# A change to a kernel

A Trainium2 kernel in raw Bass. Each change is traced through the code before it is run; then its result is given, and at the end why.

## The inputs

From the reference program:

~~~python
D_MODEL = 1024
BATCH = 1
SEQ = 256
DEPTH = 2
CHUNK = 64
D_PLE = 256
N_EVEN = (DEPTH + 1) // 2
N_ODD = DEPTH // 2
D_FF = 2816
A_HEADS = 8
A_KV_HEADS = 2
A_GROUP = A_HEADS // A_KV_HEADS
A_HEAD_DIM = 64
A_WIDTH = A_HEADS * A_HEAD_DIM
A_KV_WIDTH = A_KV_HEADS * A_HEAD_DIM
A_WINDOW = 128
A_PREV_CHUNKS = A_WINDOW // CHUNK
B_WIDTH = 512
B_BLOCKS = 8
B_BLOCK = B_WIDTH // B_BLOCKS
B_CONV = 4
RG_C = 8.0
AB_PROJ = A_WIDTH + 2 * A_KV_WIDTH + 2 * B_WIDTH
C_HEADS = 8
C_HEAD_DIM = 128
C_WIDTH = C_HEADS * C_HEAD_DIM
C_CONV = 4
C_PROJ = 4 * C_WIDTH + 2 * C_HEADS
DN_ALPHA = (2.0 * DEPTH) ** 0.25
DN_BETA = (8.0 * DEPTH) ** -0.25
LN_EPS = 1e-5
NORM_EPS = 1e-6
NEG = -1e30
GRID_W = 64
CTX_LEN = 256
HEAD_DIM = 64
A_GROUP_2 = A_HEADS // A_KV_HEADS
B_HEADS = 8
NA_ROWS = 8
NA_COLS = 16
Q_BLOCK = 128
ROPE_THETA = 10000.0
MLA_HEADS = 16
MLA_Q_LORA = 768
MLA_KV_LORA = 256
MLA_NOPE_DIM = 64
MLA_ROPE_DIM = 32
MLA_V_DIM = 64
CONV_WIDTH = 3
N_MOD = 6
EPS = 1e-6
def setup_inputs(seed=0):
    out = dict(first_inputs(seed))
    for name, value in second_inputs(seed + 1).items():
        if name != "x":
            out[name + "_2"] = value
    return out
def setup_inputs(seed=0):
    import zlib
    import numpy as np
    out = dict(_drawn_inputs(seed))
    spreads = {}
    factors = {'ple_bg': 8.0,
     'a_sinks': 8.0,
     'b_conv_b': 5.25,
     'b_ba': 8.0,
     'b_bx': 8.0,
     'c_norm_g': 8.0,
     'ctx_2': 5.83,
     'l0_q_gain_2': 8.0,
     'l0_k_gain_2': 8.0,
     'l0_rpb_2': 27.446,
     'l0_ln1_b_2': 2.795,
     'l0_conv_b_2': 8.0,
     'l0_ln2_b_2': 2.795,
     'l1_cq_gain_2': 8.0,
     'l1_ckv_gain_2': 8.0,
     'l1_w_uq_2': 5.629,
     'l1_ln1_b_2': 2.929,
     'l1_conv_b_2': 36.611,
     'l1_ln2_b_2': 2.867}
    for name, (base, spread) in spreads.items():
        noise = np.random.default_rng([zlib.crc32(name.encode()), seed]).standard_normal(out[name].shape)
        drawn = base * np.exp(spread * noise) if base else spread * noise
        out[name] = jnp.asarray(drawn.astype(out[name].dtype))
    for name, factor in factors.items():
        out[name] = (out[name] * factor).astype(out[name].dtype)
    return out
~~~

## The kernel

This version passes the check below. Parts that the changes do not touch are left out, as marked.

~~~python
from contextlib import ExitStack
import numpy as np
import concourse.bass as bass
from concourse import mybir
F32 = mybir.dt.float32
F32R = mybir.dt.float32r
ACT = mybir.ActivationFunctionType
ALU = mybir.AluOpType
AX = mybir.AxisListType
P = 128
D = 1024
KC = D // P
T = 256
F = 2816
NT = F // P
NPAIR = NT // 2
CH = 64
SLOT = 2048
# ... lines 19 to 52 left out
N_PCOL = _n
# ... lines 54 to 62 left out
RING = 5
# ... lines 64 to 79 left out
LOADS = []
# ... lines 81 to 84 left out
TILES = []
# ... lines 86 to 177 left out
NB = 6
# ... lines 179 to 195 left out
LN_GB = {name: (f"ln_g{k // 3}{k % 3}", f"ln_b{k // 3}{k % 3}") for k, name in enumerate(LN_TO_PARTS[0:6])}
# ... lines 197 to 209 left out
        self.sem, self.names, self.done = sem, list(names), 0
# ... lines 211 to 218 left out
def build_program(nc, wstream, params, consts, xin, cin, pin, wab, crow, out):
    with ExitStack() as top:
        pe, act, dve, pool, sp = nc.tensor, nc.scalar, nc.vector, nc.gpsimd, nc.sync
        sem = lambda name: top.enter_context(nc.semaphore(name))
# ... lines 223 to 239 left out
        X, H = put("X", [2, KC, T], over=("XH", 0)), put("H", [2, KC, T], over=("XH", 16384))
        xc = put("xc", [2, KC, 2, T], F32R, ("XH", 0))
        xc_whole = put("xc_whole", [2, KC, 2, T], over=("XH", 0))
        Z = put("Z", [2, KC, T])
        big = put("big", [17408])
        wh = put("wh", [NB, KC, P], F32R, ("big", 0))
        wl = put("wl", [NB, KC, P], F32R, ("big", 24576))
# ... lines 247 to 252 left out
        PV = put("PV", [N_PCOL])
# ... lines 254 to 268 left out
        ps = top.enter_context(nc.psum_tensor("ps", [P, 8, 512], F32))
        def const(name):
            return CN[:, CCOL[name]:CCOL[name] + dict(CONSTS)[name]]
        def pcol(name, i=0, n=1):
            return PV[:, PCOL[name] + i:PCOL[name] + i + n]
        ident, mean, ones = const("ident"), const("mean"), const("ones")
        xs2, xo = (put(n, [KC, 2, T], F32R, ("XH", at)) for n, at in (("xs2", 16384), ("xo", 0)))
        flat = lambda buf, k: buf[:, 2 * k:2 * k + 2, :].rearrange("p a n -> p (a n)")
# ... lines 277 to 279 left out
        in_params, in_x0, in_consts, in_p, in_ctx, in_wab, out_done = (
            sem(n) for n in ("in_params", "in_x_first", "in_consts", "in_p", "in_ctx", "in_wab", "out_done"))
        in_x = [in_x0] + [sem(f"in_x_pair{q}") for q in (1, 2, 3)]
        slot_loaded = [sem(f"slot_loaded{i}") for i in range(RING)]
        high_part, low_part = sem("high_part_done"), sem("low_part_done")
        proj_done, raw_done = sem("proj_tile_done"), sem("raw_tile_done")
        gate_up_done, down_done = sem("gate_up_done"), sem("down_done")
# ... lines 287 to 293 stand in the diff
        z_scaled, z_done, x_done = sem("z_scaled"), sem("z_done"), sem("x_done")
        mean_done, centred, squared, var_done = (sem(n) for n in ("mean_done", "centred", "squared", "var_done"))
        ln_done, rstd_done, z_normed, eps_set = (sem(n) for n in ("ln_done", "rstd_done", "z_normed", "eps_set"))
        z_paired_pool = sem("z_paired_by_pool")
        z_paired, squares_paired, down_bank = sem("z_paired"), sem("squares_paired"), sem("down_bank_done")
# ... lines 299 to 314 left out
        signal = {"wl": low_part, "pj": proj_done, "gu": gate_up_done, "dn": down_done, "ada": ada_done,
# ... lines 316 to 324 left out
        def slot(n):
            return ring[:, n % RING, :]
        def loaded(n):
            return slot_loaded[n % RING], 16 * (n // RING + 1)
        def tile_of(i):
            n, down, half = TILES[i]
            if down:
                return slot(n).rearrange("p (j c m) -> p j c m", j=2, m=P)[:, half, :, :]
            return slot(n).rearrange("p (c m) -> p c m", c=KC)[:, :, half * P:(half + 1) * P]
# ... lines 334 to 362 stand in the diff
        def dve_xlow(name, src):
            k = 4 * XSPLITS.index(name)
            for q in range(4):
                c = slice(2 * q, 2 * q + 2)
                dve.wait_ge(x_high, k + q + 1)
                dve.tensor_tensor(xs[:, c, 1, :], src[:, c, :], xs[:, c, 0, :].bitcast(F32),
                                  ALU.subtract).then_inc(x_low, 1)
        def x_split(name):
            return x_low, 4 * (XSPLITS.index(name) + 1)
        def pe_tile(i, b, parts=None, x=xs):
            w = BUF[i]
            pe.wait_ge(low_part, i + 1)
            for c in range(KC):
                if parts is not None and c % 2 == 0:
                    pe.wait_ge(x_low, parts + c // 2 + 1)
                pe.matmul(row(b), wh[:, w, c, :], x[:, c, 0, :], start=(c == 0), stop=False)
                pe.matmul(row(b), wl[:, w, c, :], x[:, c, 0, :], start=False, stop=False)
                mm = pe.matmul(row(b), wh[:, w, c, :], x[:, c, 1, :], start=False, stop=(c == KC - 1))
            mm.then_inc(proj_done, 1)
        def pe_wait_high(parts, c, normed=None):
            if normed is not None and c % 2 == 0:
                pe.wait_ge(x_even, 4 * LN_TO_PARTS.index(normed) + c // 2 + 1)
            elif c % 2 == (normed is not None):
                pe.wait_ge(x_high, parts + c // 2 + 1)
        def pe_three_tiles(i, banks, parts, x=xs, normed=None, third=None):
            def with_high(k, c):
                w = BUF[i + k]
                pe.matmul(row(banks[k]), wh[:, w, c, :], x[:, c, 0, :], start=(c == 0), stop=False)
                pe.matmul(row(banks[k]), wl[:, w, c, :], x[:, c, 0, :], start=False, stop=False)
            def with_low(k, c):
                mm = pe.matmul(row(banks[k]), wh[:, BUF[i + k], c, :], x[:, c, 1, :], start=False, stop=(c == KC - 1))
                if c == KC - 1:
                    mm.then_inc(proj_done, 1)
            pe.wait_ge(low_part, i + 2)
# ... lines 397 to 400 left out
            pe.wait_ge(low_part, i + 3)
# ... lines 402 to 405 left out
            for c in range(KC):
                if c % 2 == 0:
                    pe.wait_ge(x_low, parts + c // 2 + 1)
# ... lines 409 to 412 left out
        def x_parts(name):
            return 4 * XSPLITS.index(name)
# ... lines 415 to 417 left out
        def act_cond(j):
            act.dma_start(cond[j][:, :], crow[:, j, :]).then_inc(in_cond[j], 16)
        def act_cond_silu(j, load):
            act.wait_ge(in_cond[j], 16 * load)
            act.activation(cond[j][:, :], cond[j][:, :], ACT.Silu).then_inc(cond_ready[j], 1)
# ... lines 423 to 426 left out
        def dve_ada_both(f, n):
# ... lines 428 to 432 left out
            if n % 2 == 0:
                dve.wait_ge(*loaded(ADA_AT[a]))
# ... lines 435 to 439 left out
        def dve_ada_x(k, u):
            a = 4 * len(ADA_PAIRS) + 2 * k + (u > 0)
            block = 16 + 3 * k + u
            if u == 1:
                dve.wait_ge(*loaded(ADA_AT[a]))
# ... lines 445 to 537 left out
        def dve_centre(name, q):
# ... lines 539 to 541 left out
            dve.tensor_tensor(z, z, spread(row(ln_banks(name)[0])), ALU.subtract).then_inc(centred, 1)
# ... lines 543 to 554 left out
        def dve_less_mean(name, q):
# ... lines 556 to 561 left out
            dve.tensor_tensor(z, z, spread(row(ln_banks(name)[0])), ALU.subtract).then_inc(less_mean, 1)
# ... lines 563 to 570 left out
        def dve_low_of_gained(name, q):
            dve.wait_ge(x_high, x_parts(X_AFTER[name]) + q + 1)
            dve.wait_ge(z_gained, 8 * LNS.index(name) + 2 * q + 2)
            for c in (2 * q, 2 * q + 1):
                low = dve.scalar_tensor_tensor(xs[:, c, 1, :], Z[:, 0, c, :], pcol(LN_GB[name][1], c),
                                               xs[:, c, 0, :].bitcast(F32), ALU.add, ALU.subtract)
            low.then_inc(x_low, 1)
        def dve_modulated_low(name, q):
# ... lines 579 to 584 left out
            dve.wait_ge(x_high, x_parts(X_AFTER[name]) + q + 1)
            dve.wait_ge(low_whole, 8 * k + 2 * q + 2)
            c = slice(2 * q, 2 * q + 2)
            dve.tensor_tensor(x_target(name, 1, c), x_whole(name, c), x_target(name, 0, c).bitcast(F32),
                              ALU.subtract).then_inc(x_low, 1)
        def dve_layer_norm(name, ahead=()):
# ... lines 591 to 609 left out
        def dve_moments(name):
# ... lines 611 to 614 left out
            dve.tensor_tensor(lnv[:, 0:T], row(ln_banks(name)[1]), rstd[:, 0:T], ALU.subtract).then_inc(var_ready, 1)
# ... lines 616 to 651 left out
        def act_x_high(name, c):
# ... lines 653 to 659 left out
            if c % 2:
                h.then_inc(x_high, 1)
# ... lines 662 to 689 left out
        def act_token_norm(name):
# ... lines 691 to 701 left out
            for c in range(KC):
# ... lines 703 to 706 left out
                h.then_inc(x_high if c % 2 else x_even, 1)
        def dve_token_norm(name):
# ... lines 709 to 718 left out
            def high_half(j):
                dve.tensor_scalar(tok_z[:, j, 2 * T:4 * T], ps[:, 2 * j + 1, :], tok_mv[:, j, 0:1], tok_rs[:, j, :],
                                  ALU.subtract, ALU.mult).then_inc(tok_high_half, 1)
# ... lines 722 to 731 left out
            for q in range(4):
                dve.wait_ge(x_high, x_parts(X_AFTER[name]) + q + 1)
# ... lines 734 to 738 left out
                dve.tensor_tensor(xs[:, c, 1, :], X[:, 0, c, :], xs[:, c, 0, :].bitcast(F32), ALU.subtract).then_inc(x_low, 1)
# ... lines 740 to 746 left out
        def act_scale(name, halves=slice(0, 1)):
            if name in X_AFTER.values():
                act.wait_ge(x_high, x_parts(name) + 4)
            act.activation(Z[:, halves, :, :], X[:, halves, :, :], ACT.Copy, scale=ALPHA).then_inc(z_scaled, 1)
        def act_residual_of_gained(name, c0, c1):
            act.wait_ge(*x_split(name))
            act.wait_ge(x_high, x_parts(name) + 4)
# ... lines 754 to 758 left out
        def act_residual(name, c0=0, c1=KC):
            n, j = LN_COLS.index(name[0:4]), ln_half(name)
            if name in X_AFTER:
                act.wait_ge(*x_split(X_AFTER[name]))
                act.wait_ge(x_high, x_parts(X_AFTER[name]) + 4)
            else:
                act.wait_ge(h_made, KC)
            for c in range(c0, c1):
                z = act.activation(Z[:, j, c, :], Z[:, j, c, :], ACT.Identity, scale=ln_res[:, n, 0, c:c + 1],
# ... lines 768 to 781 left out
        def pe_ffn(f, name, normed=None):
            i0, x = TILE0[name], xs2 if name == "ffn1_1" else xs
            def three(out, wi, x_hi, x_lo, c, start):
                w = BUF[wi]
                pe.matmul(out, wh[:, w, c, :], x_hi, start=start, stop=False, skip_group_check=True)
                pe.matmul(out, wl[:, w, c, :], x_hi, start=False, stop=False, skip_group_check=True)
                return pe.matmul(out, wh[:, w, c, :], x_lo, start=False, stop=True, skip_group_check=True)
            def gate_up(t, parts=range(2)):
                for k in parts:
                    pe.wait_ge(low_part, i0 + 3 * t + k + 1)
                    for c in range(KC):
# ... lines 793 to 809 stand in the diff
                    out, w = outs[k][0], BUF[i0 + outs[k][1]]
                    pe.matmul(out, wh[:, w, c, :], x[:, c, 0, :], start=(c == 0 and k != 1), stop=False,
                              skip_group_check=True)
                    pe.matmul(out, wl[:, w, c, :], x[:, c, 0, :], start=False, stop=False, skip_group_check=True)
                def with_low(k, c):
                    return pe.matmul(outs[k][0], wh[:, BUF[i0 + outs[k][1]], c, :], x[:, c, 1, :], start=False, stop=True,
                                     skip_group_check=True)
                pe.wait_ge(low_part, i0 + 2)
                for c in range(KC):
                    pe_wait_high(x_parts(name), c, normed)
                    with_high(0, c)
                    with_high(1, c)
                pe.wait_ge(low_part, i0 + 4)
                for c in range(KC):
                    with_high(2, c)
                for c in range(KC):
                    if c % 2 == 0:
                        pe.wait_ge(x_low, x_parts(name) + c // 2 + 1)
                    with_low(0, c)
                    mm = with_low(1, c)
                mm.then_inc(gate_up_done, 1)
                for c in range(KC):
                    with_low(2, c)
            def residual_of_tokens():
# ... lines 834 to 837 left out
                r = Z if f in (1, 3) else X
# ... lines 839 to 842 left out
            def down_of_tokens(t):
                i = i0 + 3 * t + 2
                pe.wait_ge(low_part, i + 1)
# ... lines 846 to 850 left out
                for j in range(2):
                    h_hi, h_lo = hh[:, t % 2, j * P:(j + 1) * P], hl[:, t % 2, j * P:(j + 1) * P]
                    for h in range(2):
                        out = ps[:, 2 * j + h, :]
                        w_hi, w_lo = (w[:, BUF[i], 4 * h:4 * h + 4, :].rearrange("p c m -> p (c m)") for w in (wh, wl))
# ... lines 856 to 861 left out
            def down_of_features(t):
                pe.wait_ge(low_part, i0 + 3 * t + 3)
                pe.wait_ge(hidden_low, NT * f + t + 1)
                for o in range(KC):
                    mm = three(ps[:, o // 2, (o % 2) * T:(o % 2 + 1) * T], i0 + 3 * t + 2, hh[:, t % 2, :],
                               hl[:, t % 2, :], o, start=(t == 0 and o % 2 == 0))
                    if t == NT - 1 and o in (1, 3, 5):
                        mm.then_inc(down_bank, 1)
                mm.then_inc(down_done, 1)
            down = down_of_tokens if f < 4 else down_of_features
            if f:
# ... lines 873 to 880 stand in the diff
                down(t - 1)
            down(NT - 1)
        def act_ffn(f, name, src, conv=None, ahead=0, after=(), late=()):
            i0 = TILE0[name]
            if f:
                act.wait_ge(gate_up_done, NT * f)
            else:
                for q in range(4):
# ... lines 889 to 901 stand in the diff
                act.wait_ge(gate_up_done, n + 1)
                if conv is None:
                    act.activation(sg[:, k, :], gate, ACT.Silu).then_inc(silu_done, 1)
                else:
                    v = NT * (f - 4) + t
                    act.activation(cg[:, k, :], gate, ACT.Identity, scale=pcol(f"l{conv}_cw", NT + t),
                                   bias=pcol(f"l{conv}_cb", t)).then_inc(conv_mid, 1)
                    act.wait_ge(conv_side, 2 * v + 2)
                    act.activation(sg[:, k, :], cg[:, k, :], ACT.Silu).then_inc(silu_done, 1)
                act.wait_ge(hidden_done, n + 1)
                act.activation(hh[:, t % 2, :], hT[:, k, :], ACT.Copy).then_inc(hidden_high, 1)
# ... lines 913 to 923 stand in the diff
                    act_high(i0 + 3 * t + 3)
                    act_high(i0 + 3 * t + 4)
                else:
                    for i in after:
                        act_high(i)
                hidden(t)
                if t + 1 < NT:
                    act_high(i0 + 3 * t + 5)
                if f == 5 and t in (2, 3):
                    residual(t - 2)
# ... lines 934 to 941 stand in the diff
        def dve_ffn(f, name, src, coef, conv=None, ahead=0, after=(), late=(), beside=None):
            i0 = TILE0[name]
            if f == 0:
                for q in range(4):
# ... lines 946 to 954 stand in the diff
                if conv is not None:
                    v = NT * (f - 4) + t
                    dve.wait_ge(conv_mid, v + 1)
                    dve.scalar_tensor_tensor(cg[:, k, 1:T], gate[:, 0:T - 1], pcol(f"l{conv}_cw", t), cg[:, k, 1:T],
# ... lines 959 to 963 left out
                if f < 4:
                    dve.scalar_tensor_tensor(hT[:, k, :], up, 0.5 / ALPHA, sg[:, k, :], ALU.mult, ALU.mult).then_inc(hidden_done, 1)
                else:
                    dve.tensor_tensor(hT[:, k, :], sg[:, k, :], up, ALU.mult).then_inc(hidden_done, 1)
# ... lines 968 to 975 stand in the diff
                if t + 1 < NT:
                    dve_low(i0 + 3 * t + 3)
                    dve_low(i0 + 3 * t + 4)
                else:
# ... lines 980 to 982 left out
                if t + 1 < NT:
                    dve_low(i0 + 3 * t + 5)
# ... lines 985 to 993 left out
            for c in range(KC):
# ... lines 995 to 997 left out
                y, z = ps[:, c // 2, (c % 2) * T:(c % 2 + 1) * T], Z[:, 0, c, :]
# ... lines 999 to 1001 left out
        def pe_raw_tiles(section, first, n_tiles, kc, rhs, N, bank, per_slot=2, M=P):
            for t in range(n_tiles):
                n = AT[section, first + t // per_slot]
                if t % per_slot == 0:
                    pe.wait_ge(*loaded(n))
# ... lines 1007 to 1113 left out
        def act_attention(*parts, beside=()):
            steps, base = att_steps(parts)
            n = len(steps)
            for i in range(n + 3):
                j = i - 2
                if 0 <= j < n:
                    if j >= 2:
                        act.wait_ge(valued, base + j - 1)
                    for h in range(2):
                        act.wait_ge(transposed, 2 * (base + j) + h + 1)
                        act.activation(steps[j][0]["pt"][j % 2][:, 512 * h:512 * h + 512], ps[:, 4 + h, :],
                                       ACT.Copy).then_inc(p_copied, 1)
# ... lines 1126 to 1160 left out
        def ab_scores(i, banks):
            qt, hp = i // 2, i % 2
            n = FIRST["alibi"] + qt
            if hp == 0:
                pe.wait_ge(*loaded(n))
# ... lines 1166 to 1183 left out
        def pe_mixer_ab():
# ... lines 1185 to 1207 left out
            def out_chunk(n, features):
                i, c = TILE0["ab_out"] + n, (n + 4) % KC
                pe.wait_ge(x_low, 4 * XSPLITS.index("ab2") + n // 2 + 1)
                pe.wait_ge(low_part, i + 1)
# ... lines 1212 to 1233 left out
        def act_mixer_ab():
# ... lines 1235 to 1240 left out
            for t in range(12):
# ... lines 1242 to 1248 left out
                if t >= 8:
                    act.wait_ge(*tile_done(t0 + t))
                    act.activation(ab_q[:, t - 8, :], row(BANK_ORDER[t % 4]), ACT.Copy, scale=0.125).then_inc(ab_out_a, 1)
# ... lines 1252 to 1266 left out
            act.activation(ab_k[:, :], row(BANK_ORDER[0]), ACT.Copy).then_inc(ab_out_a, 1)
# ... lines 1268 to 1270 left out
            for tt in range(2):
                act.wait_ge(*raw_tile("ab_in", 1 + tt))
                act.activation(ab_v[:, tt, :], ps[:, BANK_ORDER[1 + tt], 0:P], ACT.Copy).then_inc(ab_out_a, 1)
            def y_high(q):
                c = slice(2 * q, 2 * q + 2)
                act.activation(xs[:, c, 0, :], ab_y[:, c, :], ACT.Copy).then_inc(x_high, 1)
# ... lines 1277 to 1291 left out
        def dve_mixer_ab():
# ... lines 1293 to 1355 left out
            def y_low(n, q):
                c = slice(2 * q, 2 * q + 2)
                dve.wait_ge(x_high, k + n + 1)
                dve.tensor_tensor(xs[:, c, 1, :], ab_y[:, c, :], xs[:, c, 0, :].bitcast(F32),
                                  ALU.subtract).then_inc(x_low, 1)
# ... lines 1361 to 1381 left out
        def dve_add_branch(section, name, t, coef, half=0):
# ... lines 1383 to 1386 left out
            else:
                dve.wait_ge(*raw_tile(section, 8 * half + t))
# ... lines 1389 to 1397 left out
        def pe_ple_proj(i, part):
            n = AT[f"ple_p_{i}{part}", 0]
            pe.wait_ge(*loaded(n))
# ... lines 1401 to 1425 left out
        def act_ple(i):
            t0 = TILE0[f"ple_g_{i}"]
            def x_high_of_pair(q):
                c = slice(2 * q, 2 * q + 2)
                act.wait_ge(x_ple, 2 * q + 2)
                act.activation(xs2[:, c, 0, :], X[:, 0, c, :], ACT.Copy).then_inc(x_high, 1)
# ... lines 1432 to 1454 left out
        def dve_ple(i):
            t0 = TILE0[f"ple_g_{i}"]
            def x_low_of_pair(q):
                c = slice(2 * q, 2 * q + 2)
                dve.wait_ge(x_high, x_parts("ffn1_1") + q + 1)
                dve.tensor_tensor(xs2[:, c, 1, :], X[:, 0, c, :], xs2[:, c, 0, :].bitcast(F32),
                                  ALU.subtract).then_inc(x_low, 1)
# ... lines 1462 to 1501 left out
        def act_even_high(q):
# ... lines 1503 to 1505 left out
            act.activation(e_xh[:, :, c, :], H[:, :, c, :], ACT.Copy).then_inc(e_x_high, 1)
        def dve_even_low(q):
            c = slice(2 * q, 2 * q + 2)
            dve.wait_ge(e_x_high, q + 1)
            dve.tensor_tensor(e_xl[:, :, c, :], H[:, :, c, :], e_xh[:, :, c, :].bitcast(F32),
                              ALU.subtract).then_inc(e_x_low, 1)
# ... lines 1512 to 1541 left out
        c_gate_v = Steps(sem("c_gate_vector"), ["eps", "b", "a", "neg", "sp", "g", "E", "eDm0", "eDm1", "gl", "b2", "left",
# ... lines 1543 to 1567 left out
        def pe_mixer_c():
# ... lines 1569 to 1590 left out
            def flipped(name, src, waits, bank):
# ... lines 1592 to 1662 left out
            pe.wait_ge(*loaded(FIRST["c_g"]))
# ... lines 1664 to 1787 left out
            pe_three_tiles(TILE0["c_out"], (0, 1, 2), x_parts("c2"), xo, third=lambda: pe.wait_ge(c_z_a, 8))
# ... lines 1789 to 1792 left out
        def act_mixer_c():
            t0 = TILE0["c_k"]
            def tap(t):
                act.wait_ge(*tile_done(t0 + t))
                act.activation(c_tile(t), row(C_BANK[t]), ACT.Copy, scale=pcol("c_cw", 72 + c_channel(t))).then_inc(c_tap, 1)
# ... lines 1798 to 1803 left out
            def copied(name, dst, bank):
                for g in G2:
                    act.wait_ge(*c_inv_p.at((name, g)))
                    act.activation(dst[:, g, :, :], heads_of(4 + 2 * g + bank), ACT.Copy).then_inc(*c_inv_a((name, g)))
# ... lines 1808 to 1828 left out
            act.wait_ge(*c_gate_v.at("sp"))
# ... lines 1830 to 2071 left out
            dve.scalar_tensor_tensor(g_u, g_u, 0.0, g_e, ALU.max, ALU.add).then_inc(*c_gate_v("sp"))
# ... lines 2073 to 2270 left out
        def pe_slot_tile(s, half, b, hi, lo, ready=None, before=0, N=2 * T):
# ... lines 2272 to 2326 left out
        def pe_even_mixer():
            hi, lo = (lambda c: e_xh[:, :, c, :]), (lambda c: e_xl[:, :, c, :])
# ... lines 2329 to 2408 left out
        def act_even_mixer():
# ... lines 2410 to 2427 left out
            act.activation(e_vt[:, :], ps[:, 7, :], ACT.Copy).then_inc(*e_out("vt"))
# ... lines 2429 to 2431 left out
            for t in range(4):
                act.wait_ge(raw_done, R_IN + 7 + t)
                act.activation(e_qB[:, t, :], ps[:, t, :], ACT.Copy, scale=0.125).then_inc(*e_out(f"qB{t}"))
# ... lines 2435 to 2437 left out
            act.activation(e_vA[:, :, :], four(6), ACT.Copy).then_inc(*e_out("vA"))
            for t in range(4):
                act.wait_ge(raw_done, R_IN + 11 + t)
                act.activation(e_kB[:, t, :], ps[:, t, :], ACT.Copy).then_inc(*e_out(f"kB{t}"))
# ... lines 2442 to 2444 left out
            for tt in range(4):
                act.wait_ge(raw_done, R_IN + 15 + tt)
                act.activation(e_vB[:, tt, :], ps[:, tt, :], ACT.Copy).then_inc(*e_out(f"vB{tt}"))
            def y_high(j, q):
# ... lines 2449 to 2454 left out
                act.activation(e_yh[:, j, c, :], e_y[:, j, c, :], ACT.Copy).then_inc(e_y_high, 1)
# ... lines 2456 to 2463 left out
        def dve_even_mixer():
# ... lines 2465 to 2494 left out
            def y_low(j, q):
                c = slice(2 * q, 2 * q + 2)
                dve.wait_ge(e_y_high, 4 * j + q + 1)
                dve.tensor_tensor(e_yl[:, j, c, :], e_y[:, j, c, :], e_yh[:, j, c, :].bitcast(F32),
                                  ALU.subtract).then_inc(e_y_low, 1)
# ... lines 2500 to 2518 left out
        def pe_both_ffn():
            def three(out, i, c, hi, lo, start):
                w = BUF[i]
                pe.matmul(out, fwh[:, w, c, :], hi, start=start, stop=False, skip_group_check=True)
                pe.matmul(out, fwl[:, w, c, :], hi, start=False, stop=False, skip_group_check=True)
                return pe.matmul(out, fwh[:, w, c, :], lo, start=False, stop=True, skip_group_check=True)
            def gate_up_tile(t, k):
                return F0 + 5 * (t // 2) + 2 * (t % 2) + k
            def gate_or_up(t, k, j=None):
                b, i = 4 + 2 * (t % 2) + k, gate_up_tile(t, k)
                out, x = (ps[:, b, :], slice(0, 2)) if j is None else (ps[:, b, j * T:(j + 1) * T], j)
                pe.wait_ge(low_part, i + 1)
# ... lines 2531 to 2533 left out
            def down(t):
                i = F0 + 5 * (t // 2) + 4 if t < NT - 2 else B0
                pe.wait_ge(low_part, i + 1)
# ... lines 2537 to 2543 left out
            def last_down(j, k):
                i = last_tile(NPAIR * j + k)
                hi, lo = last_parts(NPAIR * j + k)
                pe.wait_ge(low_part, i + 1)
# ... lines 2548 to 2563 left out
            for c in range(KC):
                if c % 2 == 0:
                    pe.wait_ge(x_low, x_parts("l0_c") + c // 2 + 1)
# ... lines 2567 to 2569 left out
            mm.then_inc(gate_up_done, 1)
            gate_or_up(1, 0, 1)
            gate_or_up(1, 1, 1).then_inc(gate_up_done, 1)
            down(0)
            for t in range(2, NT):
                gate_or_up(t, 0)
                gate_or_up(t, 1).then_inc(gate_up_done, 1)
# ... lines 2577 to 2587 left out
        def act_both_ffn():
# ... lines 2589 to 2607 left out
            def hidden(t, ahead=()):
                k, n = t % 2, G0 + t
                act.wait_ge(gate_up_done, n + 1)
# ... lines 2611 to 2618 left out
                buf, at = hidden_of(t)
                act.wait_ge(hidden_done, n + 1)
                act.activation(fh[:, k, :, :], buf[:, at, :, :], ACT.Copy).then_inc(hidden_high, 1)
            def last_high(m):
# ... lines 2623 to 2628 left out
                buf, at = hidden_of(2 * k)
                act.activation(next(last_parts(m)), buf[:, at:at + 2, j, :], ACT.Copy).then_inc(f_high, 1)
# ... lines 2631 to 2674 left out
        def dve_both_ffn():
# ... lines 2676 to 2706 left out
            def hidden(t, ahead=()):
# ... lines 2708 to 2719 left out
                buf, at = hidden_of(t)
                dve.wait_ge(silu_done, n + 1)
                dve.tensor_tensor(buf[:, at, :, :], fsg[:, k, :, :], up, ALU.mult).then_inc(hidden_done, 1)
                dve.wait_ge(hidden_high, n + 1)
                dve.tensor_tensor(fl[:, k, :, :], buf[:, at, :, :], fh[:, k, :, :].bitcast(F32),
                                  ALU.subtract).then_inc(hidden_low, 1)
            def last_low(m):
                j, k = divmod(m, NPAIR)
                buf, at = hidden_of(2 * k)
                hi, lo = last_parts(m)
                dve.wait_ge(f_high, m + 1)
                dve.tensor_tensor(lo, buf[:, at:at + 2, j, :], hi.bitcast(F32), ALU.subtract).then_inc(f_low, 1)
# ... lines 2732 to 2844 left out
        def act_m_high(s):
            act.wait_ge(*loaded(m_load(s)))
# ... lines 2847 to 2859 left out
            act.activation(m_wh[M_PLACE[s]][:, 0:n], slot(m_load(s))[:, 0:n], ACT.Copy).then_inc(m_w_high, 1)
        def dve_m_low(s, halves=(0, 1)):
# ... lines 2862 to 2864 left out
            low = dve.tensor_tensor(ring_low[:, m_load(s) % RING, at], slot(m_load(s))[:, at],
                                    m_wh[M_PLACE[s]][:, at].bitcast(F32), ALU.subtract)
            if halves[-1]:
                low.then_inc(m_w_low, 1)
        def act_y_high(q):
# ... lines 2870 to 2872 left out
            act.activation(m_yh[:, c, :], m_y[:, c, :], ACT.Copy).then_inc(m_y_high, 1)
        def dve_y_low(q):
            dve.wait_ge(m_y_high, q + 1)
            c = slice(2 * q, 2 * q + 2)
            dve.tensor_tensor(m_yl[:, c, :], m_y[:, c, :], m_yh[:, c, :].bitcast(F32), ALU.subtract).then_inc(m_y_low, 1)
        def pe_odd_mixer():
            pe.wait_ge(h_made, KC)
            half, both = lambda c: H[:, 0, c, :], lambda c: H[:, :, c, :]
# ... lines 2881 to 2962 left out
        def act_odd_mixer():
# ... lines 2964 to 2969 left out
            for t in range(6):
                act.wait_ge(raw_done, R_IN + t + 1)
                act.activation(m_cq_sq[:, t, :], row(t % 4), ACT.Square)
                act.activation(m_cq[:, t, :], row(t % 4), ACT.Copy).then_inc(*m_a(f"cq{t}"))
# ... lines 2974 to 2982 left out
            for q in range(3):
                act.activation(m_cqh[:, 2 * q:2 * q + 2, :], m_cq[:, 2 * q:2 * q + 2, :], ACT.Copy).then_inc(*m_a(f"cqh{q}"))
            for t in range(2):
                act.wait_ge(raw_done, R_IN + 7 + t)
                act.activation(m_ckv_sq[:, t, :], ps[:, 2 + t, :], ACT.Square)
                act.activation(m_ckv[:, t, :], ps[:, 2 + t, :], ACT.Copy).then_inc(*m_a(f"ckv{t}"))
            act.wait_ge(raw_done, R_IN + 9)
            act.activation(m_kr[0:ROPE, :], ps[0:ROPE, 0, :], ACT.Copy).then_inc(*m_a("kr"))
# ... lines 2991 to 2993 left out
            for c in range(2):
                act.activation(m_ckvh[:, c, :], m_ckv[:, c, :], ACT.Copy).then_inc(*m_a(f"ckvh{c}"))
# ... lines 2996 to 3002 left out
            for t in range(4):
                act.wait_ge(*raw_tile("l1_uq", 8 + t))
                act.activation(m_qr[:, t, :], row(t % 4), ACT.Copy, scale=m_scale).then_inc(*m_a(f"qr{t}"))
            for t in range(8):
                act.wait_ge(*raw_tile("l1_ukv", t))
                act.activation(m_k[0:NOPE, 2 * t, :], ps[0:64, t % 4, :], ACT.Copy).then_inc(*m_a(f"kn{t}"))
            for s_ in range(2):
                for tt in range(4):
                    act.wait_ge(*raw_tile("l1_ukv", 8 + 4 * s_ + tt))
                    act.activation(m_v[:, tt, s_ * 512:(s_ + 1) * 512], ps[:, tt, :],
                                   ACT.Copy).then_inc(*m_a(f"v{s_}{tt}"))
# ... lines 3014 to 3019 left out
        def dve_odd_mixer():
            dve_layer_norm("l0_2c")
            for c in range(KC):
                g, b = ln_cols("l0_2c", c)
                dve.wait_ge(z_normed, 4 * LN_LATE.index("l0_2c") + c // 2 + 1)
                dve.tensor_scalar(H[:, 1, c, :], Z[:, 1, c, :], g, b, ALU.mult, ALU.add).then_inc(h_made, 1)
            for i, (name, dst, N, n, gain) in enumerate((("cq", m_cq, T, 6, "cq_gain"),
# ... lines 3027 to 3035 left out
                if name == "cq":
                    dve_m_low(0)
                    for q in range(3):
                        dve.wait_ge(*m_a.at(f"cqh{q}"))
                        c = slice(2 * q, 2 * q + 2)
                        low = dve.tensor_tensor(m_cql[:, c, :], m_cq[:, c, :], m_cqh[:, c, :].bitcast(F32), ALU.subtract)
                    low.then_inc(*m_v_("cql"))
                    dve_m_low(1)
                else:
                    dve_m_low(2)
                    for c in range(2):
                        dve.wait_ge(*m_a.at(f"ckvh{c}"))
                        low = dve.tensor_tensor(m_ckvl[:, c, :], m_ckv[:, c, :], m_ckvh[:, c, :].bitcast(F32), ALU.subtract)
                    low.then_inc(*m_v_("ckvl"))
# ... lines 3050 to 3115 left out
        def act_program():
# ... lines 3117 to 3123 left out
            act_ffn(1, "ffn2_0", None, ahead=4, after=tiles("ple_g_0"), late=third("ple_g_0"))
            act_token_norm("ffn2_0")
            act_ple(0)
            act_ffn(2, "ffn1_1", X[:, 0], ahead=4, after=tiles("c_k"), late=third("c_k"))
# ... lines 3128 to 3133 left out
            act_ffn(3, "ffn2_1", None, ahead=4, after=tiles("ple_g_1"), late=third("ple_g_1"))
# ... lines 3135 to 3143 left out
            act_ffn(5, "l1", None, conv=1, ahead=4)
            act.preload_act_table_set("natural_log_exp_and_others")
            act_moments("l1_2")
            act_factor("l1_2")
            for c in range(0, KC, 2):
                act.wait_ge(z_normed, 4 * LN_LATE.index("l1_2") + c // 2 + 1)
# ... lines 3150 to 3155 stand in the diff
            half = lambda c: 0.5
            dve_ffn(0, "ffn1_0", X[:, 0], half, after=tiles("ab_in"), late=third("ab_in"))
            dve.wait_ge(in_consts, 16)
            dve_token_norm("ffn1_0")
            dve_mixer_ab()
            dve_norm_to_parts("ab")
            dve_ffn(1, "ffn2_0", None, half, ahead=4, after=tiles("ple_g_0"), late=third("ple_g_0"))
            dve_token_norm("ffn2_0")
            dve_ple(0)
            dve_ffn(2, "ffn1_1", X[:, 0], half, ahead=4, after=tiles("c_k"), late=third("c_k"))
# ... lines 3166 to 3168 left out
            dve_ffn(3, "ffn2_1", None, half, ahead=4, after=tiles("ple_g_1"), late=third("ple_g_1"))
# ... lines 3170 to 3175 left out
            dve_ffn(5, "l1", None, lambda c: MOD[:, 1, 40 + c, 0:1], conv=1, ahead=4)
            dve_moments("l1_2")
            dve_less_mean("l1_2", 3)
            for q in range(4):
# ... lines 3180 to 3182 left out
                dve.tensor_scalar(X[:, 0, c, :], Z[:, 0, c, :], pcol("l1_ln2g", c), pcol("l1_ln2b", c), ALU.mult,
                                  ALU.add).then_inc(out_odd, 1)
        def pool_program():
            for name in MOMENTS[:-2]:
                pool_pairs(name)
            pool.wait_ge(*m_v_.at("k_rope"))
            for h in range(0, MLA_H, 4):
                pool.tensor_copy(m_k[NOPE:NOPE + ROPE, h:h + 4, :],
                                 m_kr[0:ROPE, :].unsqueeze(1).broadcast_to([ROPE, 4, 2 * T])).then_inc(k_spread, 1)
# ... lines 3192 to 3205 stand in the diff
                    sp.wait_ge(signal[name], value)
                src = wstream[bass.ds(r, 1), :, :].rearrange("a p n -> p (a n)")
                sp.dma_start(slot(n), src).then_inc(slot_loaded[n % RING], 16)
            for q in range(4):
                sp.wait_ge(out_even, q + 1)
                sp.wait_ge(out_odd, q + 1)
                sp.dma_start(out[:, 2 * q:2 * q + 2, :], X[:, 0, 2 * q:2 * q + 2, :]).then_inc(out_done, 16)
            sp.wait_ge(out_done, 64)
# ... lines 3214 to 3292 left out
def _layout(x):
# ... lines 3294 to 3367 left out
    return dict(
        wstream=w, params=pv, consts=_consts(), xin=_features(x["x"][0].T), cin=_features(x["ctx_2"][0].T),
# ... lines 3370 to 3381 left out
~~~

## The check

Each version is built for the chip and then run in the instruction-level simulator with its race detector on. The run must end, and the outputs must be finite and agree with the reference within bounds. A version can fail by a data race, a semaphore race, a deadlock, NaN or inf, wrong values, a read of memory that it has not written, or a refusal by the build. The simulator fills memory that was never written with NaN and refuses most reads of bytes that still belong to an earlier tile. The race detector takes semaphore waits and drains, with what follows from them, as order. Queue order serves between TensorE's matmuls and transposes, except in the row-tile case below; on another engine it does not order a compute instruction's write after an earlier compute instruction's read, whatever the distance. It also counts as data races, when nothing orders them, two engines on one PSUM bank and 32-partition quadrant, reads included; two matmuls from different row tiles of one tiling mode into one bank and quadrant; and two Pool instructions in which different Q7 cores both read or both write the same 16 partitions, the cores being counted from each operand's start partition. A wait on an engine's compute instruction covers its earlier compute instructions. Most reads of SBUF or PSUM bytes last written under another tensor's name are refused, padding included.

## Change 1, to the kernel above

~~~diff
--- before.py
+++ after.py
@@ -287,7 +287,9 @@
         ada_done, in_cond = sem("ada_slot_done"), [sem("in_cond_x"), sem("in_cond_ctx")]
         x_high, x_low = sem("x_high_done"), sem("x_low_done")
         x_even = sem("x_high_even_block")
-        in_slot0, first_high, first_low = sem("in_slot0_first_half"), sem("first_half_high"), sem("first_half_low")
+        zeros_set = sem("zeros_set")
+        in_piece = [sem(f"in_slot0_piece{q}") for q in range(3)]
+        first_high, first_low = sem("first_pieces_high"), sem("first_pieces_low")
         silu_done, hidden_done = sem("silu_done"), sem("hidden_done")
         hidden_high, hidden_low = sem("hidden_high_done"), sem("hidden_low_done")
         conv_mid, conv_side = sem("conv_mid_done"), sem("conv_side_done")
@@ -334,29 +336,30 @@
         def parts_of(i):
             hi, lo = (fwh, fwl) if TILE0["l0"] <= i < TILE0["l1"] else (wh, wl)
             return hi[:, BUF[i], :, :], lo[:, BUF[i], :, :]
-        def act_high(i):
+        def act_high(i, tiles_done=1):
             act.wait_ge(*loaded(TILES[i][0]))
             if PREV[i] is not None:
                 name, value = TAKEN[PREV[i]]
                 act.wait_ge(signal[name], value)
-            act.activation(parts_of(i)[0], tile_of(i), ACT.Copy).then_inc(high_part, 1)
-        def dve_low(i):
+            act.activation(parts_of(i)[0], tile_of(i), ACT.Copy).then_inc(high_part, tiles_done)
+        def dve_low(i, tiles_done=1):
             hi, lo = parts_of(i)
             dve.wait_ge(high_part, i + 1)
-            dve.tensor_tensor(lo, tile_of(i), hi.bitcast(F32), ALU.subtract).then_inc(low_part, 1)
-        def act_high_half(i, h):
-            c = slice(4 * h, 4 * h + 4)
-            if h == 0:
-                act.wait_ge(in_slot0, 16)
-            else:
-                act.wait_ge(*loaded(TILES[i][0]))
-            act.activation(parts_of(i)[0][:, c, :], tile_of(i)[:, c, :], ACT.Copy).then_inc(high_part if h else first_high, 1)
-        def dve_low_half(i, h):
-            hi, lo = parts_of(i)
-            c = slice(4 * h, 4 * h + 4)
-            dve.wait_ge(*((high_part, i + 1) if h else (first_high, i + 1)))
-            dve.tensor_tensor(lo[:, c, :], tile_of(i)[:, c, :], hi[:, c, :].bitcast(F32),
-                              ALU.subtract).then_inc(low_part if h else first_low, 1)
+            dve.tensor_tensor(lo, tile_of(i), hi.bitcast(F32), ALU.subtract).then_inc(low_part, tiles_done)
+        def piece_columns(q):
+            return slice(SLOT // 4 * q, SLOT // 4 * (q + 1))
+        def piece_of_slot(n, q):
+            return slot(n)[:, piece_columns(q)].rearrange("p (c u m) -> p u c m", c=2, u=2)
+        def piece_of_parts(buf, n, q):
+            return buf[:, 3 * n:3 * n + 2, 2 * q:2 * q + 2, :]
+        def act_high_piece(n, q):
+            act.wait_ge(*((in_piece[q], 16) if n == 0 and q < 3 else (in_x[q], 32) if q < 3 else loaded(n)))
+            act.activation(piece_of_parts(wh, n, q), piece_of_slot(n, q), ACT.Copy).then_inc(first_high, 1)
+        def dve_low_piece(n, q):
+            dve.wait_ge(first_high, 4 * n + q + 1)
+            low = dve.tensor_tensor(piece_of_parts(wl, n, q), piece_of_slot(n, q), piece_of_parts(wh, n, q).bitcast(F32),
+                                    ALU.subtract)
+            low.then_inc(first_low, 1)
         def act_xhigh(src):
             for c in range(0, KC, 2):
                 act.activation(xs[:, c:c + 2, 0, :], src[:, c:c + 2, :], ACT.Copy).then_inc(x_high, 1)
@@ -793,17 +796,20 @@
                         mm = three(ps[:, 4 + t % 4, k * T:(k + 1) * T], i0 + 3 * t + k, x[:, c, 0, :], x[:, c, 1, :],
                                    c, start=(c == 0))
                 mm.then_inc(gate_up_done, 1)
+            def warm_up():
+                pe.wait_ge(zeros_set, 1)
+                for n in range(4):
+                    pe.matmul(ps[:, 7, :], Z[:, 0, 0, 0:P], Z[:, 0, 0:2, :], start=True, stop=True)
             def gate_up_of_input():
-                pe.wait_ge(first_low, 2)
-                for c in range(KC):
-                    if c == 4:
-                        pe.wait_ge(low_part, 2)
-                    if c % 2 == 0:
-                        pe.wait_ge(x_low, x_parts(name) + c // 2 + 1)
-                    for k in range(2):
-                        mm = three(ps[:, 4, k * T:(k + 1) * T], i0 + k, x[:, c, 0, :], x[:, c, 1, :], c,
-                                   start=(c == 0 and k == 0))
-                mm.then_inc(gate_up_done, 1)
+                for t in range(2):
+                    for c in range(KC):
+                        if c % 2 == 0:
+                            pe.wait_ge(first_low, 4 * t + c // 2 + 1)
+                            pe.wait_ge(x_low, x_parts(name) + c // 2 + 1)
+                        for k in range(2):
+                            mm = three(ps[:, 4 + t, k * T:(k + 1) * T], 3 * t + k, x[:, c, 0, :], x[:, c, 1, :], c,
+                                       start=(c == 0 and k == 0))
+                    mm.then_inc(gate_up_done, 1)
             def gate_up_first():
                 outs = [(ps[:, 4, 0:T], 0), (ps[:, 4, T:2 * T], 1), (ps[:, 5, 0:T], 3)]
                 def with_high(k, c):
@@ -873,8 +879,8 @@
                 gate_up_first()
                 gate_up(1, (1,))
             else:
+                warm_up()
                 gate_up_of_input()
-                gate_up(1)
             down(0)
             for t in range(2, NT):
                 gate_up(t)
@@ -889,13 +895,11 @@
                     c = slice(2 * q, 2 * q + 2)
                     act.wait_ge(in_x[q], 16)
                     act.activation(xs[:, c, 0, :], src[:, c, :], ACT.Copy).then_inc(x_high, 1)
-                    if q % 2:
-                        act_high_half(0, q // 2)
-                        act_high_half(1, q // 2)
-                act.dma_start(PV[:, :], params).then_inc(in_params, 16)
+                    act_high_piece(0, q)
                 act.dma_start(ident, consts[:, 0:P]).then_inc(in_ident, 16)
-                act_cond(0)
-            if f in (0, 1, 3):
+                for q in range(4):
+                    act_high_piece(1, q)
+            if f in (1, 3):
                 act_cond(1)
             def hidden(t):
                 n, k, gate = NT * f + t, t % 4, ps[:, 4 + t % 4, 0:T]
@@ -913,11 +917,18 @@
             def residual(part):
                 c0, c1 = 4 * part, 4 * part + 4
                 act_residual("l1_1", c0, c1)
-            for i in range(ahead if f else 2, 5):
-                act_high(i0 + i)
+            if f == 0:
+                act_high(2, 5)
+            else:
+                for i in range(ahead, 5):
+                    act_high(i0 + i)
             if f in (1, 3):
                 act_residual_of_gained(name, 0, KC)
             hidden(0)
+            if f == 0:
+                act.dma_start(PV[:, :], params).then_inc(in_params, 16)
+                act_cond(0)
+                act_cond(1)
             act_high(i0 + 5)
             for t in range(1, NT):
                 if t + 1 < NT:
@@ -934,8 +945,10 @@
                 if f == 0 and t == 1:
                     act.dma_start(CN[:, P:], consts[:, P:]).then_inc(in_consts, 16)
                     act.dma_start(PT_[:, :, :, :], pin).then_inc(in_p, 16)
+                if f == 0 and t == 2:
                     act_cond_silu(0, 1)
-                if t == 1 and f in (0, 1, 3):
+                    act_cond_silu(1, 1)
+                if t == 1 and f in (1, 3):
                     act_cond_silu(1, (1, 2, 2, 3)[f])
             for i in late:
                 act_high(i)
@@ -946,9 +959,9 @@
                     c = slice(2 * q, 2 * q + 2)
                     dve.wait_ge(x_high, q + 1)
                     dve.tensor_tensor(xs[:, c, 1, :], src[:, c, :], xs[:, c, 0, :].bitcast(F32), ALU.subtract).then_inc(x_low, 1)
-                    if q % 2:
-                        dve_low_half(0, q // 2)
-                        dve_low_half(1, q // 2)
+                    dve_low_piece(0, q)
+                for q in range(4):
+                    dve_low_piece(1, q)
             def hidden(t):
                 n, k = NT * f + t, t % 4
                 gate, up = ps[:, 4 + k, 0:T], ps[:, 4 + k, T:2 * T]
@@ -968,8 +981,11 @@
                 dve.wait_ge(hidden_high, n + 1)
                 dve.tensor_tensor(hl[:, t % 2, :], hT[:, k, :], hh[:, t % 2, :].bitcast(F32),
                                   ALU.subtract).then_inc(hidden_low, 1)
-            for i in range(ahead if f else 2, 5):
-                dve_low(i0 + i)
+            if f == 0:
+                dve_low(2, 5)
+            else:
+                for i in range(ahead, 5):
+                    dve_low(i0 + i)
             hidden(0)
             dve_low(i0 + 5)
             for t in range(1, NT):
@@ -3150,6 +3166,7 @@
                 act.activation(X[:, 0, c, :], Z[:, 0, c, :], ACT.Identity, scale=pcol("l1_ln2g", c),
                                bias=pcol("l1_ln2b", c)).then_inc(out_even, 1)
         def dve_program():
+            dve.memset(Z[:, 0, 0:2, :], 0.0).then_inc(zeros_set, 1)
             dve.memset(ln_eps[:, 0:1], 1e-5)
             dve.memset(ln_eps[:, 2:3], 1e-5 / ALPHA ** 2)
             dve.memset(ln_eps[:, 1:2], 1e-6).then_inc(eps_set, 1)
@@ -3192,14 +3209,17 @@
             for name in MOMENTS[-2:]:
                 pool_pairs(name)
         def sp_program():
+            def load_piece(n, q):
+                src = wstream[bass.ds(LOADS[n], 1), :, piece_columns(q)].rearrange("a p n -> p (a n)")
+                sp.dma_start(slot(n)[:, piece_columns(q)], src).then_inc(slot_loaded[n] if q == 3 else (in_piece, in_x)[n][q], 16)
             for q in range(4):
                 sp.dma_start(X[:, 0, 2 * q:2 * q + 2, :], xin[:, 2 * q:2 * q + 2, :]).then_inc(in_x[q], 16)
-                if q % 2:
-                    half = slice(SLOT // 2 * (q // 2), SLOT // 2 * (q // 2 + 1))
-                    src = wstream[bass.ds(LOADS[0], 1), :, half].rearrange("a p n -> p (a n)")
-                    sp.dma_start(slot(0)[:, half], src).then_inc(slot_loaded[0] if q == 3 else in_slot0, 16)
+                load_piece(0, q)
+            for q in range(4):
+                sp.wait_ge(x_high, q + 1)
+                load_piece(1, q)
             for n, r in enumerate(LOADS):
-                if n == 0:
+                if n < 2:
                     continue
                 if n >= RING:
                     name, value = FREED[n - RING]
~~~

### Trace

1. The hunks, in order.
 - Semaphores: `in_slot0` goes; `zeros_set` and three `in_piece` come, a net gain of three; `first_high` and `first_low` keep their names under new strings.
 - `act_high` and `dve_low` gain `tiles_done`. The half helpers become piece helpers over 512 columns of slots 0 and 1, writing `wh`/`wl` buffers 0, 1, 3, 4.
 - PE: `warm_up` on bank 7 reading `Z`; `gate_up_of_input` now does t = 0 and 1 into banks 4 and 5; `gate_up(1)` is dropped for f = 0.
 - ACT: pieces; the `PV`, `cond[0]` and `cond[1]` DMAs move behind `hidden(0)`; tiles 2 to 4 become `act_high(2, 5)`; both Silus move to t = 2.
 - DVE: pieces; `dve_low(2, 5)`; a memset of `Z[:, 0, 0:2, :]` first.
 - SP: four pieces for load 0 and four for load 1; the loop skips n < 2.

2. Piece geometry. SLOT = 2048, so piece q is columns 512q to 512q+511. `tile_of` reads a gate/up slot as eight c rows of 256, with `half` choosing 128 of them. Piece q therefore holds c = 2q and 2q+1, each with u = 0 and u = 1. `"p (c u m) -> p u c m", c=2, u=2` gives [128, 2, 2, 128], and `buf[:, 3 * n:3 * n + 2, 2 * q:2 * q + 2, :]` has the same shape. For n=0, q=3: buffers 0 and 1, c = 6 and 7. For n=1, q=0: buffers 3 and 4, c = 0 and 1. The ranges tile all eight c of each buffer, and 4 < NB = 6.

3. Are these operands legal? The input has three free dimensions (u step 128, c step 256, m step 1); the output folds c and m and needs two. The Trainium skill, in the DVE scalar-operand page, calls the tensor-tensor layout three 3-D patterns, and its SBUF page keeps the partition count separate from those pairs. Three free dimensions fit. Types are as in `act_high` and `dve_low`.

4. Does slot 1 really hold tiles 3 and 4, with `BUF[3] = 3` and `BUF[4] = 4`? `TILES`, `LOADS` and `BUF` are left out. The numbering `i0 + 3 * t + k` with down at `+2` makes t = 1's gate and up tiles 3 and 4, and the six buffers fit `BUF[i] = i` at the start. Whether load 1 is that gate/up slot cannot be read from the printed lines.

5. `in_x[q]` now serves two DMAs. Can the wait for 16 pass on a mixture? The DMA page of the Trainium skill warns that two DMAs in flight on one semaphore can do that. SP runs `sp.wait_ge(x_high, q + 1)` before `load_piece(1, q)`. ACT increments `x_high` to q+1 only after `act.wait_ge(in_x[q], 16)`, so the X load has landed in full before the second DMA starts. The value 32 then means both are complete. For q = 3 piece 1 goes to `slot_loaded[1]`, matching `loaded(1)` = 16. For n=0 the four pieces use `in_piece[0..2]` and `slot_loaded[0]`, one DMA each. No mixed count exists.

6. Deadlock at the start? SP issues X0, piece 0/0, X1, and so on through four without waiting. ACT per q: waits `in_x[q]`, writes `x_high`, waits its piece, adds `first_high`. SP then waits for `x_high` 1 to 4, all of which ACT reaches with only load-0 pieces. ACT then takes load-1 pieces. DVE takes x_low q and piece (0, q), then (1, q), in ACT's order, with `first_high >= 4 * n + q + 1` running 1 to 8. PE at t=0, c=0 waits `first_low` 1 and `x_low` 1; at c=6, 4 and 4; at t=1, c=6, `first_low` 8. Everything advances.

7. `high_part` and `low_part` counts. Tiles 0, 1, 3, 4 no longer increment, and tile 2 adds 5, so both stand at 5 as before. `dve_low(2, 5)` waits `high_part` 3, met only by the 5. `dve_low(5)` waits 6, met by `act_high(i0 + 5)`. `down(0)` waits `low_part` 3, met at 5; later values are as before. SP's reuse of slots 0 and 1, if it waits `low_part` 2 or 5, sees the increment after DVE has finished all eight pieces, and a wait covers earlier instructions. DVE's piece reads in turn follow ACT's through `first_high`.

8. Is an increment of 5 on a compute instruction allowed? The skill's overview says compute semaphores increment by 1, set beside the DMA's 16. The programming model says they can increment by 1. No printed refusal covers another amount, and nothing printed shows one above 1 on a compute instruction. This stays a risk of refusal, without proof of one.

9. PSUM in `gate_up_of_input`. `start=(c == 0 and k == 0)`: t=0 clears bank 4's bits and k=1's first matmul overwrites columns 256 to 511. t=1 does the same in bank 5. The PSUM page gives exactly this idiom: the first flag only on the first matmul, with disjoint columns. `mm.then_inc` lies inside the t loop, so `gate_up_done` is 1 then 2, replacing the one from `gate_up(1)`. ACT and DVE read bank 4 after 1 and bank 5 after 2; PE may be in bank 5 while they read bank 4, which is separate. Buffers 0 and 1 are released at 1 and 3 and 4 at 2, as the old counts had it.

10. `warm_up`: 128 output rows by 512 fp32 fill bank 7 exactly, stationary `Z[:, 0, 0, 0:P]`, moving [128, 2, 256]; both are F32. DVE's first instruction writes those `Z` bytes under that name and `zeros_set` orders it. A flat bank with a [2, T] moving operand also appears in `pe_both_ffn`. Nothing reads the result. The next PE write to bank 7 is `gate_up(3)` with `start` at c = 0, in PE order.

11. May a later writer of `Z` overtake the PE reads? Writers reached through `gate_up_done` follow PE's warm-up, since a wait covers earlier instructions. For f = 0, `residual_of_tokens` uses X. Buffers laid over `Z`, if any, are in lines left out, so an early write there cannot be excluded by text. The DVE input work of step 6 uses `xs`, `wl` and slots.

12. Moved DMAs. Could a wait on `in_params` or `cond_ready` now stand before the issue? ACT issues `PV` after `hidden(0)`, which for `conv is None` uses no `pcol`. `dve_program` before `dve_ffn(0, ...)` is fully printed: memsets only, and DVE's `hidden(0)` has the same no-conv path. `beside` is None there. The ident DMA still precedes `hidden(0)`. The two Silus at t = 2 wait `in_cond` 16 each, and f = 1 and 3 keep loads 2 and 3. The counts agree with `(1, 2, 2, 3)[f]`.

13. Weighing. No race, lost count or cycle follows from the printed lines. The riskiest new access is the second use of `in_x[q]`, closed by `sp.wait_ge(x_high, q + 1)`. What remains is the increment of 5, the unseen slot order and the unseen buffers over `Z` of step 11. The forecast is a pass.

Verdict before the run: it passes the check (chance of passing: 77 in 100).

### Result

The version passed the check. It also gave the right result on a Trainium2 chip.

## Why change 1 passed

A near version deadlocked:

~~~text
DeadlockException: Deadlock detected!
simulate(): machine quiescent with 65 timeline(s) still parked — deadlock:
  core 0 I-15668: parked on SemWait { wait: SyncWait { sync_type: semaphore, id: 135, ant_name: Some("hidden_done"), wait_mode: sem_ge_imm, wait_value: Some(2), wait_reg: None }, receive_overhead_ns: 8 }
  core 0 I-19262: parked on SemWait { wait: SyncWait { sync_type: semaphore, id: 116, ant_name: Some("high_part_done"), wait_mode: sem_ge_imm, wait_value: Some(7), wait_reg: None }, receive_overhead_ns: 7 }
[cut]
~~~

From that version to this one:

~~~diff
--- before.py
+++ after.py
@@ -919,5 +919,5 @@
                 act_residual("l1_1", c0, c1)
             if f == 0:
-                act_high(2, 3)
+                act_high(2, 5)
             else:
                 for i in range(ahead, 5):
@@ -983,5 +983,5 @@
                                   ALU.subtract).then_inc(hidden_low, 1)
             if f == 0:
-                dve_low(2, 3)
+                dve_low(2, 5)
             else:
                 for i in range(ahead, 5):
~~~

The easiest break was the absolute tile count. `dve_low` waits `dve.wait_ge(high_part, i + 1)`, and PE waits on `low_part` in the same numbering. Tiles 0, 1, 3 and 4 are now split by pieces that increment only `first_high` and `first_low`, so tile 2 must add for all five: `act_high(2, 5)` and `dve_low(2, 5)`. Then tile 5 brings `high_part` to 6 and `dve_low(5)` waits 6. This rule comes from the code.

The near version adds 3. After tile 2 `high_part` is 3; tile 5 makes it 4. At t = 1 ACT does tiles 6 and 7 before its `hidden(1)`, reaching 6. `dve_low(5)` passes, late, but `dve_low(6)` needs 7. DVE is parked on `high_part_done` 7, so it does not reach its `hidden(1)`. ACT, in `hidden(1)`, is parked on `hidden_done` 2, which DVE would supply, and cannot reach tile 8, whose increment would bring `high_part` to 7. Both parked waits in the message have these values.

The second load on `in_x[q]` is held apart from the first by `sp.wait_ge(x_high, q + 1)`, since ACT raises `x_high` only after `act.wait_ge(in_x[q], 16)`.

The trace in hindsight. The forecast was right. Step 7 decided it: pieces give nothing to `high_part`, tile 2 adds 5, and `dve_low(5)` waits 6. The near version's parked wait of 7 confirms that arithmetic from the other side. Steps 5 and 6 soundly close the shared `in_x[q]` and the start order. The result settles the doubt of step 8, a compute increment of 5, which builds and ran right on the chip, and the doubts of steps 4 and 11, which rested on left-out lines (the contents of `TILES`, `LOADS` and `BUF`, and buffers over `Z`). Step 7's remark on slot reuse was conditional, as `FREED` is also unseen.

To carry over. When tiles are moved off a cumulative semaphore onto another, recount the total that the remaining increments leave against the first later wait by absolute tile number, here 5 before `dve_low(5)` waits 6.
